# A change to a kernel

A Trainium2 kernel in raw Bass. Each change is traced through the code before it is run; then its result is given, and at the end why.

## The inputs

From the reference program:

~~~python
D_MODEL = 1024
BATCH = 1
SEQ = 256
DEPTH = 2
D_FF = 2816
FFN_HALF = 0.5
DN_HEAD_DIM = 128
DN_HEADS = D_MODEL // 128
DN_WIDTH = DN_HEADS * DN_HEAD_DIM
DN_CONV = 4
DN_CHUNK = 64
SB_HEAD_DIM = 128
SB_HEADS = D_MODEL // 128
SB_WIDTH = SB_HEADS * SB_HEAD_DIM
SB_BLOCK = 128
IN_SIZES = (3 * DN_WIDTH, DN_WIDTH, DN_HEADS, DN_HEADS, SB_WIDTH, SB_WIDTH, SB_WIDTH, D_MODEL, D_MODEL)
N_IN = 4 * DN_WIDTH + 2 * DN_HEADS + 3 * SB_WIDTH + 2 * D_MODEL
RMS_EPS = 1e-6
L2_EPS = 1e-6
CHUNK = 64
Q_BLOCK = 128
HEAD_DIM = 64
NORM_EPS = 1e-6
A_HEADS = 4
A_W = A_HEADS * HEAD_DIM
A_LEFT_CHUNKS = 8
A_MAX_REL = 128
B_HEADS = 4
B_Q_LORA = 256
B_KV_LORA = 128
B_NOPE = 64
B_ROPE = 32
B_V = 64
ROPE_THETA = 10000.0
C_HEADS = 4
C_W = C_HEADS * HEAD_DIM
FORGET_BIAS_MEAN = 3.0
CONV_CH = 256
CONV_K = 31
N_BRANCH = 4
BRANCH_W = 256
D_FF_2 = 4 * D_MODEL
IN_COLS = sum(IN_SPLITS)
_drawn_inputs = setup_inputs
def setup_inputs(seed=0):
    out = dict(first_inputs(seed))
    for name, value in second_inputs(seed + 1).items():
        if name != "x":
            out[name + "_2"] = value
    return out
def setup_inputs(seed=0):
    import zlib
    import numpy as np
    out = dict(_drawn_inputs(seed))
    spreads = {}
    factors = {'b_gate_2': 8.0,
     'rel_bias_2': 3.882,
     'g_q_lat_2': 8.0,
     'g_kv_lat_2': 7.959,
     'b_dw_2': 3.899,
     'g_conv_ln_2': 2.877,
     'b_conv_ln_2': 8.0}
    for name, (base, spread) in spreads.items():
        noise = np.random.default_rng([zlib.crc32(name.encode()), seed]).standard_normal(out[name].shape)
        drawn = base * np.exp(spread * noise) if base else spread * noise
        out[name] = __import__('jax').numpy.asarray(drawn.astype(out[name].dtype))
    for name, factor in factors.items():
        out[name] = (out[name] * factor).astype(out[name].dtype)
    return out
~~~

## The kernel

This version passes the check below. Parts that the changes do not touch are left out, as marked.

~~~python
import math
from contextlib import ExitStack
import concourse.bass as bass
from concourse import mybir
F32 = mybir.dt.float32
F32R = mybir.dt.float32r
I32 = mybir.dt.int32
ALU = mybir.AluOpType
ACT = mybir.ActivationFunctionType
AX = mybir.AxisListType
P = 128
D = 1024
T = 256
TT = T // P
KC = D // P
# ... lines 16 to 41 left out
    def __init__(self, sem, per, start=0):
        self.sem, self.per, self.start = sem, per, start
# ... lines 44 to 47 left out
def constants():
# ... lines 49 to 51 left out
    parts = {"ident": r == c, "ones": np.ones((P, P)), "le": r <= c, "ge": r >= c}
# ... lines 53 to 64 left out
def constants_2():
# ... lines 66 to 76 left out
    parts = {"ones2": np.ones((P, T)), "causal": np.where(r > c, MASKED, 0.0),
             "turn": turn, "freq": freq, "flip": r + c == P - 1,
             "even": i[:, None] % 32 == 0, "odd": i[:, None] % 32 == 1}
    at, where = 0, {}
    for name, a in parts.items():
        where[name] = (at, at + a.shape[1])
        at += a.shape[1]
    return where, np.concatenate([a.astype(np.float32) for a in parts.values()], axis=1)
CONST_AT, CONSTANTS = constants()
CONST2_AT, CONSTANTS2 = constants_2()
def hybrid_stack_kernel(nc, d, out):
    ctx = ExitStack()
    with ctx:
        def sb(name, shape, dt=F32):
            return ctx.enter_context(nc.sbuf_tensor(name, shape, dt))
        def sem(name):
            return ctx.enter_context(nc.semaphore(name))
        bank = [ctx.enter_context(nc.psum_tensor(f"bank{i}", [P, 512], F32)) for i in range(8)]
        raw = [sb(f"raw{s}", [P, UNIT]) for s in range(SLOTS)]
        whi = [sb(f"whi{s}", [P, UNIT], F32R) for s in range(SLOTS)]
        wlo = [sb(f"wlo{s}", [P, UNIT], F32R) for s in range(SLOTS)]
        x = sb("x", [P, TT, D])
        xhi = sb("xhi", [P, KC, T], F32R)
        xlo = sb("xlo", [P, KC, T], F32R)
        yhi = sb("yhi", [P, KC, T], F32R)
        ylo = sb("ylo", [P, KC, T], F32R)
        table = sb("table", [P, CONSTANTS.shape[1]])
        def const(name):
# ... lines 105 to 110 stand in the diff
        cols = sb("cols", [P, NV])
        conv_w = sb("conv_w", [P, DEPTH * 96])
        dt_bias = sb("dt_bias", [P, DEPTH * HEADS])
        a_log = sb("a_log", [P, DEPTH * HEADS])
        sumsq = sb("sumsq", [P, 4])
        lnv = sb("lnv", [P, TT])
        rstd = sb("rstd", [P, TT])
        arena = sb("arena", [P, ARENA])
        gate_bias = sb("gate_bias", [P, DEPTH * 32])
        dw = sb("dw", [P, DEPTH * 62])
        b_forget = sb("b_forget", [P, DEPTH * 4])
        rotary = sb("rotary", [96, 2 * T])
        rows = arena[:, 4096:4224]
        gate_rows = arena[0:DEPTH * 32, 4608:4736]
        dw_rows = arena[0:DEPTH * 62, 4736:4864]
        ext = arena[0:DEPTH * 4, 4864:5248]
        positions = arena[64:96, 5248:5504].bitcast(I32)
        angle, turns, angle_tmp = [arena[64:96, 5504 + i * 256:5760 + i * 256] for i in range(3)]
        bias_rows = nc.dram_tensor("bias_rows", [DEPTH * 4, 384], F32, kind="Internal")
        def bias_by_row(l):
            return bass.AP(tensor=bias_rows, offset=l * 4 * 384 + 1, ap=[[1, P], [384, 4], [1, T]])
        conv_rows = arena[0:96, 4352:4608].rearrange("p (l n) -> p l n", l=DEPTH)
        pre = [sb(f"pre{i}", [P, 2, T + 3]) for i in range(2)]
        small = sb("small", [P, 256])
        later_keys = sb("later_keys", [P, 384])
        ba_w = (sb("ba_raw", [P, KC, 16]), sb("ba_hi", [P, KC, 16], F32R), sb("ba_lo", [P, KC, 16], F32R))
# ... lines 137 to 139 left out
        hhi = [yhi[:, 2 * i:2 * i + 2, :] for i in range(2)]
        hlo = [ylo[:, 2 * i:2 * i + 2, :] for i in range(2)]
# ... lines 142 to 207 left out
        def split_hi(e, n):
# ... lines 209 to 211 left out
            e.activation(whi[s][:], raw[s][:], ACT.Copy).then_inc(hi_done[s], 1)
        def split_hi_half(e, n, i):
# ... lines 214 to 217 left out
            up = e.activation(whi[s][:, part], raw[s][:, part], ACT.Copy)
            if i:
                up.then_inc(hi_done[s], 1)
        def split_lo(e, n):
# ... lines 222 to 224 left out
            e.tensor_tensor(wlo[s][:], raw[s][:], whi[s][:].bitcast(F32), ALU.subtract).then_inc(lo_done[s], 1)
# ... lines 226 to 296 left out
        def rstd_act(e, j, between=None):
            e.wait_ge(x_early, 2 * j + 1)
            e.activation(xn[:, 0, :], x[:, 0, :], ACT.Square, accum_out=sumsq[:, 0:1]).then_inc(sumsq_done, 1)
# ... lines 300 to 304 left out
            e.activation(xn[:, 1, 0:512], x[:, 1, 0:512], ACT.Square, accum_out=sumsq[:, 1:2]).then_inc(sumsq_done, 1)
# ... lines 306 to 310 left out
            e.activation(xn[:, 1, 512:], x[:, 1, 512:], ACT.Square, accum_out=sumsq[:, 3:4]).then_inc(sumsq_done, 1)
# ... lines 312 to 319 left out
        def xhi_act(e, j, gain):
            for c in range(KC):
                e.wait_ge(xt_done, j * KC + (c + 1))
                e.activation(xhi[:, c, :], tp[c], ACT.Copy, scale=gain(c)).then_inc(xhi_done, 1)
# ... lines 324 to 331 left out
        def xlo_dve(e, j, gain):
            for c in range(KC):
                e.wait_ge(xhi_done, j * KC + (c + 1))
                e.scalar_tensor_tensor(xlo[:, c, :], tp[c], gain(c), xhi[:, c, :].bitcast(F32),
                                       ALU.mult, ALU.subtract).then_inc(xlo_done, 1)
# ... lines 337 to 427 left out
        def ffn1_act(e, l, r0, u0, j, f, gain):
# ... lines 429 to 452 left out
            def split_h(i):
# ... lines 454 to 457 left out
                e.activation(hhi[i % 2].rearrange("p c t -> p (c t)"), hbuf, ACT.Copy).then_inc(hhi_done, 1)
# ... lines 459 to 494 left out
        def ffn1_dve(e, l, r0, u0, j, f, gain):
# ... lines 496 to 508 left out
            def log_sigmoid_of_gate(i):
                n = f * FF1_BLOCKS + i
                e.wait_ge(ln_gate, n + 1)
                e.scalar_tensor_tensor(eg, gate_of(i)[:], 0.0, eg, ALU.min, ALU.subtract).then_inc(log_sigmoid, 1)
# ... lines 513 to 521 left out
            def split_h(i):
                e.wait_ge(hhi_done, f * FF1_BLOCKS + i + 1)
                e.tensor_tensor(hlo[i % 2].rearrange("p c t -> p (c t)"), hbuf,
                                hhi[i % 2].rearrange("p c t -> p (c t)").bitcast(F32), ALU.subtract).then_inc(hlo_done, 1)
            split_lo(e, unit(r0, u0 + 2))
            for i in range(FF1_BLOCKS):
                if i:
                    split_lo(e, unit(r0, u0 + 3 * i + 1))
                log_sigmoid_of_gate(i)
                split_lo(e, unit(r0, u0 + (3 * i + 2 if i else 3)))
                gate_h(i)
                if 0 < i < FF1_BLOCKS - 1:
                    split_lo(e, unit(r0, u0 + 3 * i + 3))
                split_h(i)
                if first and i == 0:
                    setup_dve(e)
            if first:
                tables_dve(e)
            split_lo(e, unit(r0, u0 + U_FFN1))
            border_dve(e, unit(r0, u0 + 32), 0.5, j)
        KINDS = ("q", "k", "v", "sq", "sk", "sv", "z")
        KIND_COL = (0, D, 2 * D, 4 * D + 16, 5 * D + 16, 6 * D + 16, 3 * D)
        GATE_A_COL, GATE_B_COL = 7 * D + 16, 8 * D + 16
        BA_COL = 4 * D
        IN1 = (("sk", 0), ("sq", 0), ("q", 0), ("sv", 0), ("sk", 1), ("q", 1), ("sq", 1), ("sv", 1), ("q", 2), ("sk", 2),
               ("sq", 2), ("q", 3), ("sv", 2), ("sk", 3), ("k", 0), ("sq", 3), ("sv", 3), ("k", 1), ("k", 2), ("z", 0),
               ("k", 3), ("z", 1), ("v", 0), ("z", 2), ("v", 1), ("z", 3), ("v", 2), ("v", 3))
        N1 = len(IN1)
        CONV = [n for n in range(N1) if IN1[n][0] in ("q", "k", "v")]
        PLAIN = [n for n in range(N1) if n not in CONV]
        SILU = [n for n in range(N1) if IN1[n][0] in ("q", "k", "v", "z")]
        NORM = [n for n in range(N1) if IN1[n][0] in ("q", "k", "sq", "sk")]
        HEAD_AT = (6, 8, 11, 13, 15, 17, 20, 22)
        TAIL = 2
        PAIRS = 8
        feat = [arena[:, k * 2048:(k + 1) * 2048].rearrange("p (h t) -> p h t", t=T) for k in (0, 1, 2, 4, 5)]
        qT, kT, vT, sqT, skT = feat
        zT = arena[:, 6144:8192].rearrange("p (h t) -> p h t", t=T)
        sv = arena[:, 12288:14336].rearrange("p (t n) -> p t n", t=TT)
# ... lines 561 to 566 stand in the diff
            a = 8192 + (j * GROUPS + g) * 512
            return arena[:, a:a + 512].rearrange("p (i n) -> p i n", i=4)
        Ab, Mb, Lb, Ub, Tb = [[dbuf(g, j) for g in range(GROUPS)] for j in range(5)]
        egb = [arena[:, 18464 + g * 256:18464 + (g + 1) * 256].rearrange("p (i n) -> p i n", i=2) for g in range(GROUPS)]
        T_blocks = arena[:, 16384:18432].rearrange("p (b c) -> p b c", c=BLK)
        M_blocks = arena[:, 10240:12288].rearrange("p (b c) -> p b c", c=BLK)
        small_l, small_t, small_o = [arena[:, a:a + n] for a, n in ((10240, 256), (10496, 256), (10752, 64))]
        quarter = [p[:, :, 3:3 + T] for p in pre]
        merged = arena[:, 8192:10240].rearrange("p (c t) -> p c t", t=T)
        sgms = [arena[:, a:a + 512].rearrange("p (h t) -> p h t", h=2) for a in (10240, 11264)]
        ba_turn = sg[0][0:16, 0:T]
        ytmp = arena[:, 10752:11264].rearrange("p (h t) -> p h t", h=2)
        ba, bt, bu, beta, gg, cum, ebg = [small[:, i * 32:(i + 1) * 32] for i in range(7)]
        ekd = small[:, 224:232]
        glast = small[:, 232:240]
        ba_raw, ba_hi, ba_lo = ba_w
        def ev(name, per):
            return Event(sem(name), per)
        ba_in = ev("ba_in", 1)
        V = {n: ev(n, p) for n, p in dict(
# ... lines 587 to 593 stand in the diff
            attn_done=4, m_ready=4, gathered=1, l_compact=1, t_first=1, t_outer=14, t_step=14, spread=4, scattered=4, t_kept_v=2,
            t_kept_s=2, m_product=12, w_kept=12, tu_product=16, tu_done=16,
            kv_turned=4, k_scaled=4, v_scaled=4, uw_product=4, u_kept=4, w_copied=4, s_product=4, s_kept=4,
            ws_product=4, v_new=4, q_decayed=4, od_product=4, od_squared=4, od_sum=4, od_ln=4, od_r=4, od_norm=4,
            od_gated=4, oa_hi=4, oa_lo=4,
            p_abs=8, p_exp=8, p_ln=8, p_min=8, p_sigmoid=8, p_scaled=8, p_merged=8, m_hi=4, m_lo=4).items()}
        V["ba_lo_done"].start = 1
        def mix1_unit(r0, u0, n):
            return unit(r0, u0 + n)
        def mix1_sync(e, l, r0, u0):
            w = d["w_in"]
            def columns(w, c):
                return w[l, :, c:c + 256].rearrange("(c p) n -> p c n", p=P)
            e.wait_ge(V["ba_lo_done"].sem, 1 + l)
            e.dma_start(ba_raw[:], w[l, :, BA_COL:BA_COL + 16].rearrange("(c p) n -> p c n", p=P)).then_inc(ba_in.sem, 16)
            for n in range(N1):
                kind, g = IN1[n]
                load_unit(e, unit(r0, u0 + n), columns(w, KIND_COL[KINDS.index(kind)] + g * 256), as_in, True)
            for k, (gc, wb) in enumerate(((GATE_B_COL, d["w_branch_b"]), (GATE_A_COL, d["w_branch_a"]))):
                for g in range(4):
                    n = N1 + 8 * k + 2 * g
                    load_unit(e, unit(r0, u0 + n), columns(w, gc + g * 256), as_in)
                    load_unit(e, unit(r0, u0 + n + 1), columns(wb, g * 256), as_in)
            for g in range(4):
                load_unit(e, unit(r0, u0 + 44 + g),
                          d["w_out"][l, g * 256:(g + 1) * 256, :].rearrange("(c p) n -> p c n", p=P), as_out)
# ... lines 620 to 631 left out
        def head_at(n, after):
            return HEAD_AT.index(n - after) if n - after in HEAD_AT else None
        def mix1_pe(e, l, r0, u0, j):
            norm_pe(e, j)
            e.wait_ge(*V["ba_hi_done"](l))
            e.wait_ge(*V["ba_lo_done"](l))
            for c in range(KC):
                chunk_ready(e, j, c)
                mm = product3(e, bank[4][0:16, 0:T], ba_hi[:, c, :], ba_lo[:, c, :], xhi[:, c, :], xlo[:, c, :],
                              c == 0, c == KC - 1)
            mm.then_inc(V["ba_product"].sem, 1)
            for n in range(N1 + TAIL):
                if n < N1:
                    if n >= 2:
                        kept_unit(e, l, n - 2)
                    if IN1[n][0] == "sv":
                        row_unit(e, unit(r0, u0 + n), bank[n % 2], xhi, xlo)
                    else:
                        feature_product(e, unit(r0, u0 + n), bank[n % 2], xhi, xlo)
                if n == 1:
                    e.wait_ge(*V["ba_copied"](l))
                    e.sem_inc(tensor_waited)
                    for t in range(TT):
                        mm = e.transpose(bank[4][:, t * 16:(t + 1) * 16], ba_turn[:, t * P:(t + 1) * P], ident[0:16, 0:16])
                    mm.then_inc(V["ba_turned"].sem, 1)
                if n == 4:
                    e.wait_ge(*V["g_done"](l))
# ... lines 659 to 668 stand in the diff
                    stick_out_pe(e, l, head_at(n, 2))
                if head_at(n, 0) is not None:
                    stick_scores_pe(e, l, head_at(n, 0))
            mix1_delta_pe(e, l, r0, u0)
            for n in range(2, PAIRS):
                pair_gate_pe(e, l, r0, u0, n)
                pair_branch_pe(e, l, r0, u0, n)
            e.wait_ge(*V["od_gated"](l, GROUPS - 1))
            part = [(xhi[:, 2 * g:2 * g + 2, :], xlo[:, 2 * g:2 * g + 2, :]) for g in range(4)]
            for g in range(2):
                e.wait_ge(*V["m_lo"](l, g))
                row_product(e, unit(r0, u0 + 44 + g), *part[g], g == 0)
            e.wait_ge(*V["m_lo"](l, 2))
            last_rows(e, unit(r0, u0 + 46), part[2], unit(r0, u0 + 47), part[3], lambda: e.wait_ge(*V["m_lo"](l, 3)))
        def pair_gate_pe(e, l, r0, u0, n):
            if n == 1:
                e.wait_ge(*V["l_done"](l, place(2)))
            elif 2 <= n < 4:
                e.wait_ge(*V["od_r"](l, 2 * n - 4))
            elif n >= 4:
                e.wait_ge(*V["p_scaled"](l, n - 2))
            feature_product(e, unit(r0, u0 + N1 + 2 * n), gate_bank(n), xhi, xlo)
        def pair_branch_pe(e, l, r0, u0, n):
            if n < 2:
                e.wait_ge(*V["l_done"](l, place(2 * n + 1)))
            elif n < 4:
# ... lines 695 to 697 left out
            feature_product(e, unit(r0, u0 + N1 + 2 * n + 1), branch_out_bank(n), yhi, ylo)
# ... lines 699 to 702 left out
        def kept_unit(e, l, n):
            if n in CONV:
                e.wait_ge(*V["pre_copied"](l, CONV.index(n)))
            else:
                e.wait_ge(*V["kept"](l, PLAIN.index(n)))
        def norm_input(e, l, n):
            if n in SILU:
                e.wait_ge(*V["silu"](l, SILU.index(n)))
            else:
                e.wait_ge(*V["kept"](l, PLAIN.index(n)))
# ... lines 713 to 715 left out
        def home(n):
            kind, g = IN1[n]
            return HOME[KINDS.index(kind)][:, 2 * g:2 * g + 2, :].rearrange("p h t -> p (h t)")
        def silu_log_act(e, l, n):
            m = SILU.index(n)
            if n in CONV:
                e.wait_ge(*V["tap"](l, CONV.index(n) * 4 + 3))
            else:
                e.wait_ge(*V["kept"](l, PLAIN.index(n)))
            if m >= 2:
                e.wait_ge(*V["silu"](l, m - 2))
            e.activation(sg[m % 2], home(n), ACT.Abs).then_inc(V["s_abs"].sem, 1)
# ... lines 728 to 731 left out
        def silu_exp_act(e, l, n):
            m = SILU.index(n)
            e.wait_ge(*V["s_min"](l, m))
            e.activation(sg[m % 2], sg[m % 2], ACT.Exp).then_inc(V["s_sigmoid"].sem, 1)
        def silu_min_dve(e, l, n):
            m = SILU.index(n)
            e.wait_ge(*V["s_ln"](l, m))
            e.scalar_tensor_tensor(sg[m % 2], home(n), 0.0, sg[m % 2], ALU.min, ALU.subtract).then_inc(V["s_min"].sem, 1)
        def silu_pool(e, l, n):
            m = SILU.index(n)
            e.wait_ge(*V["s_sigmoid"](l, m))
            e.tensor_tensor(home(n), home(n), sg[m % 2], ALU.mult).then_inc(V["silu"].sem, 1)
        def keep_unit_act(e, l, r0, u0, n):
            kind, g = IN1[n]
            wait_unit(e, r0, u0, n)
            if n in CONV:
                i = CONV.index(n)
                if i >= 2:
                    e.wait_ge(*V["tap"](l, (i - 2) * 4 + 3))
                e.activation(pre[i % 2][:, :, 3:3 + T], b2(n % 2), ACT.Copy).then_inc(V["pre_copied"].sem, 1)
            elif kind == "sv":
                e.activation(sv[:, :, g * 256:(g + 1) * 256], b2(n % 2), ACT.Copy).then_inc(V["kept"].sem, 1)
            else:
                e.activation(home(n), bank[n % 2][:], ACT.Copy).then_inc(V["kept"].sem, 1)
        def mix1_act(e, l, r0, u0, j):
            split_hi(e, unit(r0, u0))
# ... lines 758 to 763 stand in the diff
                    stick_softplus_act(e, l, head_at(n, 1))
                if n == N1 - 1:
                    keep_unit_act(e, l, r0, u0, n)
                if n + 2 <= N1 + 1:
                    split_hi(e, unit(r0, u0 + n + 2))
                if n == 0:
                    e.wait_ge(*V["ba_product"](l))
                    e.activation(ba_turn, bank[4][0:16, 0:T], ACT.Copy).then_inc(V["ba_copied"].sem, 1)
                if n - 1 in SILU and n < N1 - 1:
                    silu_log_act(e, l, n - 1)
                if head_at(n, 3) is not None:
                    stick_keep_act(e, l, head_at(n, 3))
                if n == 5:
                    small_act_2(e, l)
                if n < N1 - 1:
                    keep_unit_act(e, l, r0, u0, n)
                if n == N1 - 1:
                    silu_log_act(e, l, n - 1)
                if n == 2:
                    small_act_1(e, l)
                if head_at(n, 1) is not None:
                    stick_weights_act(e, l, head_at(n, 1))
                if n - 2 in NORM:
                    m = NORM.index(n - 2)
                    norm_input(e, l, n - 2)
# ... lines 789 to 794 stand in the diff
                    e.wait_ge(*V["square_sum"](l, m))
                    if m >= 2:
                        e.wait_ge(*V["normed"](l, m - 2))
                    e.activation(rr[m % 2], bank[2 + m % 2][:], ACT.Ln, bias=eps, scale=1.0 / P if kind[0] == "s" else 1.0)\
                     .then_inc(V["ln_sum"].sem, 1)
                    e.wait_ge(*V["ln_sum"](l, m))
                    bias = ln_scale if kind in ("q", "sq") else 0.0
                    e.activation(rr[m % 2], rr[m % 2], ACT.Exp, scale=-0.5, bias=bias).then_inc(V["rnorm"].sem, 1)
                if n - 1 in SILU and n < N1:
                    silu_exp_act(e, l, n - 1)
            mix1_delta_act(e, l, r0, u0)
            for n in range(2, PAIRS):
                for i in (0, 1):
                    m = N1 + 2 * n + i + 2
                    if N1 + 7 <= m < U_MIX1:
                        split_hi(e, unit(r0, u0 + m))
                    if i == 0:
                        pair_gate_act(e, l, r0, u0, n)
                    else:
                        pair_sigmoid_act(e, l, n)
                    if n == PAIRS - 1 and i == 0:
                        merged_hi_act(e, l, r0, u0, 0)
                if n == 3:
                    oa_act(e, l, r0, u0)
            for g in range(1, 4):
                merged_hi_act(e, l, r0, u0, g)
            split_hi(e, unit(r0, u0 + 46))
            split_hi(e, unit(r0, u0 + 47))
        def merged_hi_act(e, l, r0, u0, g):
            e.wait_ge(*V["p_merged"](l, 4 + g))
            wait_unit(e, r0, u0, 42)
            e.activation(xhi[:, 2 * g:2 * g + 2, :], merged[:, 2 * g:2 * g + 2, :], ACT.Copy).then_inc(V["m_hi"].sem, 1)
        def merged_lo_dve(e, l, g):
            e.wait_ge(*V["m_hi"](l, g))
            e.tensor_tensor(xlo[:, 2 * g:2 * g + 2, :], merged[:, 2 * g:2 * g + 2, :],
                            xhi[:, 2 * g:2 * g + 2, :].bitcast(F32), ALU.subtract).then_inc(V["m_lo"].sem, 1)
# ... lines 831 to 849 left out
        def oa_act(e, l, r0, u0):
            wait_unit(e, r0, u0, N1 + 7)
            for g in range(GROUPS):
                e.wait_ge(*V["od_gated"](l, g))
                e.activation(yhi[:, 2 * g:2 * g + 2, :], qT[:, 2 * g:2 * g + 2, :], ACT.Copy).then_inc(V["oa_hi"].sem, 1)
        def mix1_dve(e, l, r0, u0, j):
            e.wait_ge(*V["ba_hi_done"](l))
            e.tensor_tensor(ba_lo[:], ba_raw[:], ba_hi[:].bitcast(F32), ALU.subtract).then_inc(V["ba_lo_done"].sem, 1)
            xlo_dve(e, j, lambda c: col("mix_norm", l, c))
            split_lo(e, unit(r0, u0 + 1))
            for n in range(N1 + TAIL):
                if n - 5 in NORM:
                    m = NORM.index(n - 5)
                    kind, g = IN1[n - 5]
                    e.wait_ge(*V["rnorm"](l, m))
                    h = home(n - 5)
                    if kind in ("q", "k"):
                        e.tensor_tensor(h, h, rr[m % 2], ALU.mult).then_inc(V["normed"].sem, 1)
                    else:
                        e.scalar_tensor_tensor(h, h, col("sb_q_norm" if kind == "sq" else "sb_k_norm", l), rr[m % 2],
                                               ALU.mult, ALU.mult).then_inc(V["normed"].sem, 1)
# ... lines 871 to 884 left out
                if n in CONV:
                    kind, g = IN1[n]
                    i, k = CONV.index(n), KINDS.index(kind)
# ... lines 888 to 908 left out
            for n in range(2, PAIRS):
# ... lines 910 to 920 left out
                if n == 3:
                    for g in range(GROUPS):
                        e.wait_ge(*V["oa_hi"](l, g))
                        e.tensor_tensor(ylo[:, 2 * g:2 * g + 2, :], qT[:, 2 * g:2 * g + 2, :],
                                        yhi[:, 2 * g:2 * g + 2, :].bitcast(F32), ALU.subtract).then_inc(V["oa_lo"].sem, 1)
# ... lines 926 to 933 left out
        def pair_min_dve(e, l, n):
            e.wait_ge(*V["p_ln"](l, n))
            e.scalar_tensor_tensor(gate_home(n), halves_of(gate_bank(n)), 0.0, gate_home(n), ALU.min, ALU.subtract)\
# ... lines 937 to 958 left out
        def small_act_1(e, l):
            e.wait_ge(*V["ba_turned"](l))
            e.activation(ba, bank[4][:, 0:32], ACT.Copy).then_inc(V["ba_kept"].sem, 1)
# ... lines 962 to 988 left out
        def small_act_2(e, l):
            e.wait_ge(*V["cum_product"](l))
            e.activation(cum[:, 0:16], bank[7][:, 0:16], ACT.Copy).then_inc(V["cum_kept"].sem, 1)
# ... lines 992 to 996 left out
        def stick_scores_pe(e, l, h):
            zb = bank[4 + h % 2]
            for kind in ("sq", "sk"):
                e.wait_ge(*V["normed"](l, NORM.index(IN1.index((kind, h // 2)))))
# ... lines 1001 to 1005 left out
        def stick_sums_pe(e, l, g):
# ... lines 1007 to 1010 left out
            e.matmul(R[:, 128:256], ones, sp[:, 256:384], start=False, stop=True, skip_group_check=True)
            e.matmul(R[:, 256:384], ge, sp[:, 256:384], start=True, stop=True, skip_group_check=True)\
             .then_inc(V["r_product"].sem, 1)
        def stick_out_pe(e, l, g):
            w = att[g % 2][2]
            e.wait_ge(*V["w_exp"](l, g))
            e.wait_ge(*V["kept"](l, PLAIN.index(IN1.index(("sv", g // 2)))))
# ... lines 1018 to 1022 left out
            e.matmul(o[:, 0:256], sv[:, 0, g * P:(g + 1) * P], w[:, 0:256], start=True, stop=False,
                     skip_group_check=True)
            e.matmul(o[:, 128:256], sv[:, 1, g * P:(g + 1) * P], w[:, 256:384], start=False, stop=True,
                     skip_group_check=True).then_inc(V["o_product"].sem, 1)
        def stick_masked_dve(e, l, h):
            if l == 0 and h == 0:
                e.wait_ge(consts, CONSTS + 2)
            e.wait_ge(*V["z_product"](l, h))
            if h >= 2:
                e.wait_ge(*V["w_exp"](l, h - 2))
            e.tensor_tensor(att[h % 2][0], bank[4 + h % 2][:, 0:384], later_keys[:], ALU.add).then_inc(V["z_kept"].sem, 1)
        def stick_softplus_act(e, l, h):
            z, sp, w = att[h % 2]
            e.wait_ge(*V["z_kept"](l, h))
            if h >= 2:
                e.wait_ge(*V["r_product"](l, h - 2))
            e.activation(sp, z, ACT.Abs).then_inc(V["z_abs"].sem, 1)
            e.wait_ge(*V["z_abs"](l, h))
            e.activation(sp, sp, ACT.Exp, scale=-1.0).then_inc(V["z_exp"].sem, 1)
            e.wait_ge(*V["z_exp"](l, h))
            e.activation(sp, sp, ACT.Ln, bias=one).then_inc(V["z_ln"].sem, 1)
        def stick_weights_act(e, l, g):
            z, sp, w = att[g % 2]
            e.wait_ge(*V["z_minus"](l, g))
            if g >= 2:
                e.wait_ge(*V["o_product"](l, g - 2))
            e.activation(w, z, ACT.Exp).then_inc(V["w_exp"].sem, 1)
        def stick_keep_act(e, l, g):
            e.wait_ge(*V["o_product"](l, g))
            e.activation(yhi[:, g, :], bank[6 + g % 2][:, 0:256], ACT.Copy).then_inc(V["o_hi"].sem, 1)
        def stick_softplus_dve(e, l, h):
            z, sp, w = att[h % 2]
            e.wait_ge(*V["z_ln"](l, h))
            e.scalar_tensor_tensor(sp, z, 0.0, sp, ALU.max, ALU.add).then_inc(V["softplus"].sem, 1)
        def stick_minus_dve(e, l, g):
            z, sp, w = att[g % 2]
            e.wait_ge(*V["r_product"](l, g))
            e.tensor_tensor(z, z, bank[4 + g % 2][:, 0:384], ALU.subtract).then_inc(V["z_minus"].sem, 1)
        def stick_keep_dve(e, l, g):
            e.wait_ge(*V["o_hi"](l, g))
            e.tensor_tensor(ylo[:, g, :], bank[6 + g % 2][:, 0:256], yhi[:, g, :].bitcast(F32), ALU.subtract)\
             .then_inc(V["o_lo"].sem, 1)
        def finish_waits(e):
            e.sem_inc(pool_waited)
        def tile_col(a, g, i):
            c = (i % 2) * 8 + 2 * g + i // 2
            return a[:, c:c + 1]
        def halves(a, s, both):
            b = 1 << s
            return a.rearrange("p (k o b) -> p k o b", o=2, b=b) if both else a.rearrange("p (k b) -> p k b", b=b)
        def kk_pe(e, g):
            for i in range(4):
                h, t = 2 * g + i // 2, i % 2 * P
                mm = e.matmul(b4(4 + g)[:, i, :], kT[:, h, t:t + P], kT[:, h, t:t + P], start=True, stop=True)
            mm.then_inc(V["kk"].sem, 1)
        KK_ORDER = (1, 2, 3, 0)
        def place(g):
            return KK_ORDER.index(g)
        def mix1_delta_pe(e, l, r0, u0):
# ... lines 1082 to 1090 left out
            e.wait_ge(*V["normed"](l, len(NORM) - 1))
# ... lines 1092 to 1185 left out
            for g in range(GROUPS):
                e.wait_ge(*V["od_squared"](l, g))
                e.matmul(bank[4 + g][:], ones, Mb[g].rearrange("p i n -> p (i n)"), start=True, stop=True)\
# ... lines 1189 to 1195 left out
        def mix1_delta_act(e, l, r0, u0):
# ... lines 1197 to 1217 left out
            e.activation(small_l, bank[0][:, 0:256], ACT.Copy).then_inc(V["l_compact"].sem, 1)
            split_hi(e, unit(r0, u0 + N1 + 4))
            pair_gate_act(e, l, r0, u0, 1)
            for b in (2, 3):
                e.wait_ge(*V["scattered"](l, b))
                e.activation(T_blocks[:, :, 4 * b:4 * b + 4], b4(b).rearrange("p c k -> p k c"), ACT.Copy)\
# ... lines 1224 to 1227 left out
            for g in range(GROUPS):
                e.wait_ge(*V["kv_turned"](l, g))
                e.wait_ge(*V["ebg_done"](l))
                for i in range(4):
                    e.activation(Mb[g][:, i, :], b4(g)[:, i, :], ACT.Copy, scale=tile_col(ebg, g, i))
                e.wait_ge(*V["ekd_done"](l, g))
                for hh in range(2):
                    up = e.activation(vT[:, 2 * g, hh * P:(hh + 1) * P], b4(g)[:, 2 * hh, :], ACT.Copy,
                                      scale=ekd[:, 2 * g + hh:2 * g + hh + 1])
                up.then_inc(V["k_scaled"].sem, 1)
            for g in range(GROUPS):
                e.wait_ge(*V["uw_product"](l, g))
                e.activation(kT[:, 2 * g, :], bank[4 + g][:, 0:256], ACT.Copy).then_inc(V["w_copied"].sem, 1)
            for g in range(GROUPS):
                e.wait_ge(*V["s_product"](l, g))
                e.activation(kT[:, 2 * g + 1, :], bank[4 + g][:, 256:512], ACT.Copy).then_inc(V["s_kept"].sem, 1)
            for g in range(GROUPS):
                e.wait_ge(*V["od_product"](l, g))
                e.activation(flat(Mb[g]), bank[g][:], ACT.Square).then_inc(V["od_squared"].sem, 1)
# ... lines 1247 to 1256 left out
        def blocks_dve(e, l):
            L, Tc = [a.rearrange("p (c r) -> p c r", c=BLK) for a in (small_l, small_t)]
            e.wait_ge(*V["l_compact"](l))
            e.tensor_tensor(small_t, const("eye"), small_l, ALU.subtract).then_inc(V["t_first"].sem, 1)
            e.wait_ge(*V["t_first"](l))
            for j in range(1, BLK - 1):
# ... lines 1263 to 1269 left out
                e.tensor_tensor(Tc[:, 0:j, j + 1:BLK], Tc[:, 0:j, j + 1:BLK], o, ALU.subtract).then_inc(V["t_step"].sem, 1)
# ... lines 1271 to 1278 left out
        def mix1_delta_dve(e, l, r0, u0):
            def keep_last(g):
                e.wait_ge(*V["g_rows"](l, g))
                e.wait_ge(*V["x_abs"](l, g))
                for hh in range(2):
                    up = e.tensor_tensor(glast[:, 2 * g + hh:2 * g + hh + 1], b4(g)[:, 2 * hh, P - 1:P],
                                         tile_col(cum, g, 2 * hh), ALU.subtract)
# ... lines 1286 to 1317 left out
            for s in range(LOW, LEVELS):
# ... lines 1319 to 1322 left out
                for g in range(GROUPS):
                    e.wait_ge(*V["tu_product"](l, (s - LOW) * 4 + 4 + g))
                    if s < LEVELS - 1:
                        t = pairs(Tb[g], s)[:, :, :, 0, :]
                        e.tensor_tensor(t, t, packed(b4(4 + g), s), ALU.subtract)
                    u = pairs(Ub[g], s)[:, :, :, 1, :]
                    e.tensor_tensor(u, u, packed(b4(g), s), ALU.subtract).then_inc(V["tu_done"].sem, 1)
                if s < LEVELS - 1:
                    split_lo(e, unit(r0, u0 + N1 + 1 + s))
            for g in range(GROUPS):
                e.wait_ge(*V["kv_turned"](l, g))
                for i in range(4):
                    up = e.tensor_scalar(Tb[g][:, i, :], b4(4 + g)[:, i, :], tile_col(beta, g, i), None, ALU.mult)
                up.then_inc(V["v_scaled"].sem, 1)
            for g in range(GROUPS):
                e.wait_ge(*V["uw_product"](l, g))
                e.tensor_copy(flat(Lb[g]), bank[g][:]).then_inc(V["u_kept"].sem, 1)
            for g in range(GROUPS):
                e.wait_ge(*V["ws_product"](l, g))
                e.wait_ge(*V["u_kept"](l, g))
                e.tensor_tensor(vT[:, 2 * g + 1, :].rearrange("p (h n) -> p h n", h=2), Lb[g][:, 1:4:2, :],
                                b4(4 + g)[:, 0:2, :], ALU.subtract).then_inc(V["v_new"].sem, 1)
            for g in range(GROUPS):
                e.wait_ge(*V["od_r"](l, g))
                o = qT[:, 2 * g:2 * g + 2, :].rearrange("p h t -> p (h t)")
                e.scalar_tensor_tensor(o, bank[g][:], col("dn_out_norm", l), flat(Tb[g]), ALU.mult, ALU.mult)\
                 .then_inc(V["od_norm"].sem, 1)
        def mix1_pool(e, l):
            def mask_decay(g):
                e.wait_ge(*V["decay"](l, g))
                e.tensor_tensor(Ab[g], Mb[g], le.unsqueeze(1).to_broadcast([P, 4, P]), ALU.mult)\
                 .then_inc(V["a_mask"].sem, 1)
# ... lines 1355 to 1360 stand in the diff
                if g == 3:
                    mask_decay(g)
                e.wait_ge(*V["l_done"](l, place(g)))
                e.wait_ge(*V["a_mask"](l, g))
                finish_waits(e)
                e.tensor_tensor(Mb[g], Lb[g], const("below").unsqueeze(1).to_broadcast([P, 4, P]), ALU.mult)\
                 .then_inc(V["m_ready"].sem, 1)
            silu_pool(e, l, N1 - 1)
            for g in range(GROUPS):
                e.wait_ge(*V["egb_done"](l, g))
                e.wait_ge(*V["qk"](l, g))
                q2 = qT[:, 2 * g:2 * g + 2, P:T]
                e.tensor_tensor(q2, q2, egb[g], ALU.mult).then_inc(V["q_decayed"].sem, 1)
            for g in range(GROUPS):
                e.wait_ge(*V["od_norm"](l, g))
                o = qT[:, 2 * g:2 * g + 2, :]
                e.tensor_tensor(o, o, zT[:, 2 * g:2 * g + 2, :], ALU.mult).then_inc(V["od_gated"].sem, 1)
        IN2 = ("bq", "bkv", "dval", "dgate", "aq", "ak", "av", "cq", "ck", "cv")
        IN2_COL = {"aq": 0, "ak": 256, "av": 512, "bq": 768, "bkv": 1024, "cq": 1184, "ck": 1440, "cv": 1696,
                   "dval": 1956, "dgate": 2212}
        CF_COL = 1952
        G2, B2, O2 = 10, 26, 30
        HD = 64
        H2 = 4
        ATT = 12
# ... lines 1386 to 1484 left out
        def sums_pe(e, l):
# ... lines 1486 to 1488 left out
            e.matmul(bank[4][:, P:T], forget[:, 0, :], ones, start=True, stop=False)
# ... lines 1490 to 1517 left out
        def mix2_pe(e, l, r0, u0, j):
# ... lines 1519 to 1526 left out
            for n in range(B2):
# ... lines 1528 to 1551 left out
                if n == 2:
                    e.wait_ge(*W["lat_sq"](l, 1))
                    e.wait_ge(*W["cf_kept"](l))
                    e.matmul(bank[2][:, 0:T], ones, lat_sq[0][:, 0:T], start=True, stop=False)
                    e.matmul(bank[2][:, 0:T], ones, lat_sq[0][:, T:2 * T], start=False, stop=True)
                    e.matmul(bank[2][:, T:2 * T], ones, lat_sq[1][:, 0:T], start=True, stop=True).then_inc(W["lat_sum"].sem, 1)
# ... lines 1558 to 1575 left out
                if n == MEAN_AT:
                    e.wait_ge(*W["tap"](l, CONV_K - 1))
                    e.wait_ge(*W["rope_done"](l, 1))
                    e.matmul(bank[4][:, 0:T], ones, cy[:, 0:T], start=True, stop=False)
                    e.matmul(bank[4][:, 0:T], ones, cy[:, T:2 * T], start=False, stop=True).then_inc(W["mean"].sem, 1)
                if n == MEAN_AT + 2:
                    e.wait_ge(*W["c_sq"](l))
                    e.matmul(bank[4][:, 0:T], ones, csq[:, 0:T], start=True, stop=False)
                    e.matmul(bank[4][:, 0:T], ones, csq[:, T:2 * T], start=False, stop=True).then_inc(W["c_var"].sem, 1)
            for q in range(4):
                s, _ = unit(r0, u0 + B2 + q)
                split_ready(e, unit(r0, u0 + B2 + q))
                for n in range(4):
# ... lines 1589 to 1600 left out
                    for b in range(2):
                        for c in range(2):
                            k = 2 * n + c
                            mm = product3(e, o[:, b * T:(b + 1) * T], as_in(whi[s])[:, k, b * P:(b + 1) * P],
                                          as_in(wlo[s])[:, k, b * P:(b + 1) * P], yhi[:, k, :], ylo[:, k, :],
# ... lines 1606 to 1670 left out
                     skip_group_check=True).then_inc(W["o_product"].sem, 1)
# ... lines 1672 to 1679 left out
        def mix2_act(e, l, r0, u0, j):
            split_hi(e, unit(r0, u0))
            e.wait_ge(small_in, l * 64 + 64)
            e.activation(cf_hi, cf_raw, ACT.Copy).then_inc(W["cf_hi"].sem, 1)
            norm_act(e, j, lambda c: col("g_mix_2", l, c), unit(r0, u0 + 1))
            for n in range(O2 + 2):
# ... lines 1686 to 1688 left out
                if g >= 0:
# ... lines 1690 to 1692 left out
                    e.activation(xhi[:, 2 * g:2 * g + 2, :], merged2[:, 2 * g:2 * g + 2, :], ACT.Copy)\
# ... lines 1694 to 1696 left out
                if n == 0:
                    e.wait_ge(*W["cf_product"](l))
                    e.activation(cf_turn, bank[4][0:H2, 0:T], ACT.Copy).then_inc(W["cf_copied"].sem, 1)
                if n == 2:
                    e.wait_ge(*W["cf_turned"](l))
                    e.activation(cfy, bank[2][:, 0:8], ACT.Copy).then_inc(W["cf_kept"].sem, 1)
                    e.wait_ge(*W["kept"](l, 1))
                    e.activation(lat_sq[0], bqlat.rearrange("p c t -> p (c t)"), ACT.Square).then_inc(W["lat_sq"].sem, 1)
                    e.activation(lat_sq[1][:, 0:T], bkv[:, 0, :], ACT.Square).then_inc(W["lat_sq"].sem, 1)
# ... lines 1706 to 1715 left out
                if i is not None:
# ... lines 1717 to 1719 left out
                    e.activation(PTb[i % 2], bank[2][:, 0:384], ACT.Copy).then_inc(W["pt_kept"].sem, 1)
# ... lines 1721 to 1731 left out
                if p is not None:
                    e.wait_ge(*W["o_product"](l, 2 * p + 1))
                    e.activation(yhi[:, p, :], value2(2 * p)[:, 0:T], ACT.Copy).then_inc(W["o_hi"].sem, 1)
# ... lines 1735 to 1754 left out
                if n == MEAN_AT + 2:
                    e.wait_ge(*W["centred"](l))
                    e.activation(csq, cy, ACT.Square).then_inc(W["c_sq"].sem, 1)
# ... lines 1758 to 1772 left out
                if n == MEAN_AT + 6:
                    e.wait_ge(*W["c_out"](l))
                    e.activation(yhi[:, 6:8, :].rearrange("p c t -> p (c t)"), cy, ACT.Copy).then_inc(W["c_hi"].sem, 1)
# ... lines 1776 to 1783 left out
        def keep_unit2_act(e, l, r0, u0, n):
# ... lines 1785 to 1793 left out
            elif IN2[n] == "dval":
                e.wait_ge(*W["pads"](l))
                e.activation(dpad[:, :, CONV_K - 1:], b2(n % 2), ACT.Copy).then_inc(W["kept"].sem, 1)
            elif IN2[n] == "dgate":
                e.activation(dgate, src, ACT.Copy).then_inc(W["kept"].sem, 1)
            else:
                dst = KEEP2[IN2[n]].rearrange("p c t -> p (c t)")
                e.activation(dst, src, ACT.Copy, scale=0.125 if IN2[n] in ("aq", "cq") else 1.0).then_inc(W["kept"].sem, 1)
        def keep_up_act(e, l):
            e.wait_ge(*W["up_product"](l, 0))
            for i in range(2):
                up = e.activation(bqh[0:96, 2 * i:2 * i + 2, :],
                                  bank[3 + i][0:96, :].rearrange("p (h t) -> p h t", h=2), ACT.Copy)
# ... lines 1807 to 1809 left out
            for i in range(2):
                up = e.activation(bkh[0:HD, 2 * i:2 * i + 2, :],
                                  bank[5 + i][0:HD, :].rearrange("p (h t) -> p h t", h=2), ACT.Copy)
            up.then_inc(W["up_kept"].sem, 1)
            e.wait_ge(*W["v_product"](l))
            e.activation(bv.rearrange("p t n -> p (t n)"), bank[7][:], ACT.Copy).then_inc(W["v_kept"].sem, 1)
# ... lines 1816 to 1838 left out
        def mix2_dve(e, l, r0, u0, j):
            e.wait_ge(*W["cf_hi"](l))
            e.tensor_tensor(cf_lo, cf_raw, cf_hi.bitcast(F32), ALU.subtract).then_inc(W["cf_lo"].sem, 1)
# ... lines 1842 to 1844 left out
            for n in range(O2 + 2):
                k = chain(n, 1)
                if k is not None:
                    e.wait_ge(*W["g_ln"](l, k))
                    e.scalar_tensor_tensor(gates[:, k, :], gates[:, k, :], 0.0, gtmp[k % 2], ALU.min, ALU.subtract)\
# ... lines 1850 to 1875 left out
                if p is not None:
                    e.wait_ge(*W["o_hi"](l, p))
                    e.tensor_tensor(ylo[:, p, :], value2(2 * p)[:, 0:T], yhi[:, p, :].bitcast(F32), ALU.subtract)\
# ... lines 1879 to 1882 left out
                if g >= 0:
                    e.wait_ge(*W["m_hi"](l, g))
                    e.tensor_tensor(xlo[:, 2 * g:2 * g + 2, :], merged2[:, 2 * g:2 * g + 2, :],
                                    xhi[:, 2 * g:2 * g + 2, :].bitcast(F32), ALU.subtract).then_inc(W["m_lo"].sem, 1)
# ... lines 1887 to 1900 left out
                if n == 5:
                    e.wait_ge(*W["cf_ln"](l))
                    e.scalar_tensor_tensor(lf, cfy, 0.0, cfe, ALU.min, ALU.subtract).then_inc(W["lf"].sem, 1)
                    e.wait_ge(*W["d_ln"](l))
                    e.scalar_tensor_tensor(rtmp2, dgate, 0.0, rtmp2, ALU.min, ALU.subtract).then_inc(W["d_min"].sem, 1)
# ... lines 1906 to 1928 left out
                if n == MEAN_AT + 5:
                    e.wait_ge(*W["c_l"](l))
                    e.scalar_tensor_tensor(csq, cy, 0.0, csq, ALU.min, ALU.subtract).then_inc(W["c_min"].sem, 1)
                if n == MEAN_AT + 6:
                    e.wait_ge(*W["c_hi"](l))
                    e.tensor_tensor(ylo[:, 6:8, :].rearrange("p c t -> p (c t)"), cy,
                                    yhi[:, 6:8, :].rearrange("p c t -> p (c t)").bitcast(F32), ALU.subtract)\
# ... lines 1936 to 1971 left out
        def mix2_pool(e, l, j):
            e.wait_ge(x_new, 1 + j)
            finish_waits(e)
# ... lines 1975 to 1977 left out
            finish_waits(e)
# ... lines 1979 to 1981 left out
            finish_waits(e)
# ... lines 1983 to 1985 left out
            finish_waits(e)
# ... lines 1987 to 1991 left out
            finish_waits(e)
# ... lines 1993 to 1996 left out
            for q in range(4):
                m = merged2[:, 2 * q:2 * q + 2, :].rearrange("p c t -> p (c t)")
                for n in range(1, 4):
# ... lines 2000 to 2002 left out
                    finish_waits(e)
# ... lines 2004 to 2038 left out
        def ffn2_act(e, l, r0, u0, j):
            split_hi(e, unit(r0, u0))
            norm_act(e, j, lambda c: col("g_ffn_2", l, c), unit(r0, u0 + 1))
            def square(i):
# ... lines 2043 to 2045 left out
                e.activation(hbuf, eg, ACT.Square).then_inc(W["square"].sem, 1)
            def split_h(i):
# ... lines 2048 to 2051 left out
                e.activation(hhi[i % 2].rearrange("p c t -> p (c t)"), hbuf, ACT.Copy).then_inc(W["h_hi"].sem, 1)
# ... lines 2053 to 2060 left out
        def ffn2_dve(e, l, r0, u0, j):
# ... lines 2062 to 2069 left out
            def split_h(i):
                e.wait_ge(*W["h_hi"](l, i))
                e.tensor_tensor(hlo[i % 2].rearrange("p c t -> p (c t)"), hbuf,
                                hhi[i % 2].rearrange("p c t -> p (c t)").bitcast(F32), ALU.subtract)\
# ... lines 2074 to 2116 left out
        def _(e):
# ... lines 2118 to 2127 left out
            finish_waits(e)
# ... lines 2129 to 2204 left out
~~~

## The check

Each version is built for the chip and then run in the instruction-level simulator with its race detector on. The run must end, and the outputs must be finite and agree with the reference within bounds. A version can fail by a data race, a semaphore race, a deadlock, NaN or inf, wrong values, a read of memory that it has not written, or a refusal by the build. The simulator fills memory that was never written with NaN and refuses most reads of bytes that still belong to an earlier tile.

## Change 1, to the kernel above

~~~diff
--- before.py
+++ after.py
@@ -105,6 +105,7 @@
             a, b = CONST_AT[name]
             return table[:, a:b]
         ident, ones, le, ge = const("ident"), const("ones"), const("le"), const("ge")
+        ones_r = sb("ones_r", [P, P], F32R)
         const_cols = sb("const_cols", [P, 4])
         eps, one, ln_scale, half_pi = [const_cols[:, i:i + 1] for i in range(4)]
         NV = 104
@@ -561,6 +562,8 @@
         HOME = [qT, kT, vT, sqT, skT, None, zT]
         sg = [arena[:, 14336 + i * 512:14848 + i * 512] for i in range(2)]
         sqr = [arena[:, 15360 + i * 512:15872 + i * 512] for i in range(2)]
+        sqh = [yhi[:, 4 + 2 * i:6 + 2 * i, :].rearrange("p c t -> p (c t)") for i in range(2)]
+        sql = [ylo[:, 4 + 2 * i:6 + 2 * i, :].rearrange("p c t -> p (c t)") for i in range(2)]
         rr = [arena[:, 16384 + i * 512:16896 + i * 512] for i in range(2)]
         att = [[arena[:, 17408 + (i * 3 + j) * 384:17792 + (i * 3 + j) * 384] for j in range(3)] for i in range(2)]
         def dbuf(g, j):
@@ -587,7 +590,7 @@
             ba_hi_done=1, ba_lo_done=1, ba_product=1, ba_copied=1, ba_turned=1, ba_kept=1, exp_b=1, one_b=1, beta_done=1, a_shift=1, abs_a=1,
             exp_a=1, ln_a=1, softplus_a=1, exp_alog=1, g_done=1, cum_product=1, cum_kept=1, exp_cum=1, ebg_done=1,
             pre_copied=12, tap=48, kept=16, s_abs=16, s_exp=16, s_ln=16, s_min=16, s_sigmoid=16, silu=16,
-            squared=16, square_sum=16, ln_sum=16, rnorm=16, normed=16,
+            squared=16, square_hi=16, square_lo=16, ones_rounded=1, square_sum=16, ln_sum=16, rnorm=16, normed=16,
             z_product=8, z_kept=8, z_abs=8, z_exp=8, z_ln=8, softplus=8, r_product=8, z_minus=8,
             w_exp=8, o_product=8, o_hi=8, o_lo=8,
             g_rows=4, x_abs=4, glast_kept=4, ekd_done=4, egb_done=4, kk=4, qk=4, decay=4, a_mask=4, l_done=4,
@@ -659,10 +662,14 @@
                     e.matmul(bank[7][:, 0:16], le, gg[:, 0:16], start=True, stop=True).then_inc(V["cum_product"].sem, 1)
                 if n - 3 in NORM:
                     m = NORM.index(n - 3)
-                    e.wait_ge(*V["squared"](l, m))
+                    if l == 0 and m == 0:
+                        e.wait_ge(*V["ones_rounded"](l))
+                    e.wait_ge(*V["square_hi"](l, m))
+                    e.wait_ge(*V["square_lo"](l, m))
                     if m >= 2:
                         e.wait_ge(*V["ln_sum"](l, m - 2))
-                    e.matmul(bank[2 + m % 2][:], ones, sqr[m % 2], start=True, stop=True).then_inc(V["square_sum"].sem, 1)
+                    e.matmul(bank[2 + m % 2][:], ones_r[:], sqh[m % 2], start=True, stop=False)
+                    e.matmul(bank[2 + m % 2][:], ones_r[:], sql[m % 2], start=False, stop=True).then_inc(V["square_sum"].sem, 1)
                 if head_at(n, 1) is not None:
                     stick_sums_pe(e, l, head_at(n, 1))
                 if head_at(n, 2) is not None:
@@ -758,6 +765,7 @@
             e.wait_ge(ba_in.sem, l * 16 + 16)
             e.wait_ge(multiplied[(u0 - 4) % SLOTS], r0 + (u0 - 4) // SLOTS + 1)
             e.activation(ba_hi[:], ba_raw[:], ACT.Copy).then_inc(V["ba_hi_done"].sem, 1)
+            e.activation(ones_r[:], ones, ACT.Copy).then_inc(V["ones_rounded"].sem, 1)
             norm_act(e, j, lambda c: col("mix_norm", l, c), unit(r0, u0 + 1))
             for n in range(N1 + TAIL):
                 if head_at(n, 1) is not None:
@@ -789,6 +797,7 @@
                     if m >= 2:
                         e.wait_ge(*V["square_sum"](l, m - 2))
                     e.activation(sqr[m % 2], home(n - 2), ACT.Square).then_inc(V["squared"].sem, 1)
+                    e.activation(sqh[m % 2], home(n - 2), ACT.Square).then_inc(V["square_hi"].sem, 1)
                 if n - 4 in NORM:
                     m = NORM.index(n - 4)
                     kind, g = IN1[n - 4]
@@ -1355,6 +1364,13 @@
             for n in range(N1 + TAIL):
                 if n - 1 in SILU and n < N1:
                     silu_pool(e, l, n - 1)
+                if n - 2 in NORM:
+                    m = NORM.index(n - 2)
+                    e.wait_ge(*V["squared"](l, m))
+                    e.wait_ge(*V["square_hi"](l, m))
+                    finish_waits(e)
+                    e.tensor_tensor(sql[m % 2], sqr[m % 2], sqh[m % 2].bitcast(F32), ALU.subtract)\
+                     .then_inc(V["square_lo"].sem, 1)
             for g in (0, 1, 2):
                 mask_decay(g)
             for g in KK_ORDER:
~~~

### Trace

1. The diff, hunk by hunk.
   - `ones_r`: new SBUF tensor [128,128] F32R, 512 bytes per partition.
   - `sqh[i]`, `sql[i]`: views of `yhi` and `ylo`. i=0 is chunks 4:6, i=1 is chunks 6:8, each flattened to [128,512].
   - New semaphores `square_hi` (16), `square_lo` (16), `ones_rounded` (1).
   - PE: the square-sum matmul in `bank[2 + m % 2]` becomes two F32R matmuls. The wait on `squared` becomes waits on `square_hi` and `square_lo`, with `ones_rounded` once.
   - ACT: one rounding copy of `ones` per layer, and a second Square per norm unit into `sqh`.
   - Pool: a subtraction into `sql` per norm unit, in trip n-2.

2. Trip numbers. `IN1` gives NORM = 0,1,2,4,5,6,8,9,10,11,13,14,15,17,18,20, which is 16 entries and agrees with `squared=16`. ACT writes `sqh[m % 2]` in trip NORM[m]+2: m=0 in trip 2, m=7 (n=9) in trip 11, m=12 (n=15) in trip 17, m=13 (n=17) in trip 19, m=14 (n=18) in trip 20, m=15 (n=20) in trip 22. PE sums m in trip NORM[m]+3, and Pool subtracts in trip NORM[m]+2. All of these fall below N1+TAIL = 30.

3. Is every new operand legal? The Squares write F32R on ScalarE from SBUF. Pool reads `sqr`, reads `sqh` bitcast to F32 and writes `sql`, all in SBUF, so the rule that GpSimd cannot touch PSUM is not met. The two matmuls write 512 fp32 columns, exactly one 2 KiB bank, with start then stop. `rearrange("p c t -> p (c t)")` covers two adjacent chunks of 256, which is contiguous. `ones_r` adds 512 bytes; the total cannot be formed because `ARENA`, `UNIT` and `SLOTS` are left out.

4. Can the new waits deadlock? PE trip n needs `square_lo` of unit n-3, from Pool trip n-1. That Pool trip first runs `silu_pool(e, l, n - 2)`, which needs `s_sigmoid` from `silu_exp_act` at the end of ACT trip n-1. ACT trip n-1 keeps unit n-1, a product PE issued in its trip n-1, and its `square_sum` wait for unit n-5 is served in PE trip n-2. Among the printed lines every wait points to an earlier trip, so no cycle shows.

5. Reuse within the pair. ACT's Squares for m+2 follow `e.wait_ge(*V["square_sum"](l, m - 2))`, whose matmuls followed `square_hi` and `square_lo` of the same slot. Pool has therefore finished reading `sqr` and `sqh`, and its write of `sql` for m+2 waits on `squared(m+2)`, later still. Between units of the norm itself the slots are ordered.

6. `ones_r`: written on ACT in each layer. For l=0 PE waits on `ones_rounded`, which orders the first read. In l=1 PE waits on `square_hi`, issued later on ACT, and on `square_lo`. ACT's queue is strict FIFO, so the waited increment on the later Square, `square_hi`, covers the copy too. The many ACT waits between the copy and `square_hi(1, 0)` include chains through PE and DVE. None printed names `ones_rounded`, and for this order none has to; the bytes rewritten are identical.

7. Who else uses `yhi` and `ylo` chunks 4 to 7 in this loop? `stick_keep_act` holds `e.activation(yhi[:, g, :], bank[6 + g % 2][:, 0:256], ACT.Copy)`, and `stick_keep_dve` writes `ylo[:, g, :]` from `yhi[:, g, :]`, for g = 0..7. ACT calls the first under `head_at(n, 3)` with HEAD_AT = (6,8,11,13,15,17,20,22). Heads 0 to 3 land in trips 9, 11, 14, 16 and use chunks 0 to 3, apart from the scratch. Heads 4, 5, 6, 7 land in trips 18, 20, 23, 25 and use chunks 4, 5, 6, 7. The scratch is still live until PE's sum for m=15 in trip 23, so the lifetimes overlap.

8. First overlap: m=12 with head 4. ACT trip 17 writes squares to `yhi[:, 4:6]`. PE reads them in trip 18, after the unit product and after `square_lo(12)`. ACT trip 18 then calls `stick_keep_act(4)`, which waits only on `o_product(4)`. That increment comes from `stick_out_pe` in PE trip 17 (`head_at(n, 2)`, 15+2), before the trip-18 sum is issued. Does something earlier in ACT trip 18 wait for the sum? `stick_softplus_act(5)` waits on `z_kept(5)`, fed by scores issued at the end of PE trip 17, and on `r_product(3)`. `split_hi` of unit 20 has omitted waits, but a free-slot wait concerns units already multiplied and a load. `square_sum(12)` is awaited on ACT only for `ln_sum`, in trip 19, and by m=14's Square in trip 20. So ACT may overwrite chunk 4 while PE or Pool still reads the squares, with no printed order between them.

9. Second overlap: m=14 with heads 4 and 5. In ACT trip 20 `stick_keep_act(5)` writes `yhi[:, 5, :]` and signals `o_hi`. Later in the same trip the Square for m=14 writes all of `yhi[:, 4:6, :]`. Its waits are `norm_input` (silu of unit 18) and `square_sum(12)`; neither is `o_lo(4)` or `o_lo(5)`. DVE's `stick_keep_dve(5)` starts at `o_hi(5)` and reads that same chunk, so ACT's write races DVE's read. Pool's `sql[0]` likewise writes `ylo[:, 4:6]` against DVE's write of `ylo[:, 5, :]`.

10. Values on even a lucky schedule: heads 4 and 5 are already stored when m=14's squares cover them, and nothing stores them again. `pair_branch_pe` then multiplies `yhi`, `ylo` as the stick output, so half the upper heads would be squares. Heads 6 and 7 (trips 23, 25) are written after m=15's Square in trip 22, but head 6 can overwrite chunk 6 before PE's m=15 sum in trip 23, the shape of step 8.

11. Weighing. The scratch takes over buffers that the stick heads fill in the same loop. Wrong values are certain if the run reaches the end. The unordered accesses of steps 8 and 9 come earlier, in trips 18 to 20 of the first layer, and the race detector looks at ordering, not at luck. The forecast is a data race on `yhi`/`ylo` chunks 4 to 7, with wrong values as the fallback.

Verdict before the run: it fails with a data race (chance of passing: 3 in 100).

### Result

The version failed with a data race.

~~~text
RaceCondition: Single-core race (core 0)
WRITE(yhi) without proper synchronization with prior op READ(yhi) which is PE instruction #2358, but this WRITE is only synchronized with PE instructions through #2309.
Prior Instruction I-12188 :  PE Matmult wait:S[ln_sum]>=11 out=[dt.float32@bank2_set:[[512, 128], [1, 512]]] in=[dt.float32r@yhi_set+1024:[[2048, 128], [1, 512]], dt.float32r@ones_r_set:[[128, 128], [1, 128]]] start_tensor_calc=True stop_tensor_calc=False tile_size=(128, 128) tile_position=(0, 0) 
Current Instruction I-2029 : ACT Activation wait:S[o_product]>=5 out=[dt.float32r@yhi_set+1024:[[2048, 128], [1, 256]]] in=[dt.float32@bank6_set:[[512, 128], [1, 256]], 0, 1, 0] func=ActivationFunctionType.Copy  update:S[o_hi]++1
~~~

## Trying a fix

Step 8 found it: at `o_product` 5, head 4's ACT store into `yhi` +1024 is not ordered after PE's m=12 read, `ln_sum` 11. Step 9's overlap also needs mending. Scratch confined to chunks 6:8 leaves heads 4 and 5 alone; reuse and head 6 then need `square_sum` waits.

~~~diff
--- before.py
+++ after.py
@@ -563,6 +563,6 @@
         sg = [arena[:, 14336 + i * 512:14848 + i * 512] for i in range(2)]
         sqr = [arena[:, 15360 + i * 512:15872 + i * 512] for i in range(2)]
-        sqh = [yhi[:, 4 + 2 * i:6 + 2 * i, :].rearrange("p c t -> p (c t)") for i in range(2)]
-        sql = [ylo[:, 4 + 2 * i:6 + 2 * i, :].rearrange("p c t -> p (c t)") for i in range(2)]
+        sqh = [yhi[:, 6:8, :].rearrange("p c t -> p (c t)") for i in range(2)]
+        sql = [ylo[:, 6:8, :].rearrange("p c t -> p (c t)") for i in range(2)]
         rr = [arena[:, 16384 + i * 512:16896 + i * 512] for i in range(2)]
         att = [[arena[:, 17408 + (i * 3 + j) * 384:17792 + (i * 3 + j) * 384] for j in range(3)] for i in range(2)]
@@ -795,6 +795,6 @@
                     m = NORM.index(n - 2)
                     norm_input(e, l, n - 2)
-                    if m >= 2:
-                        e.wait_ge(*V["square_sum"](l, m - 2))
+                    if m >= 1:
+                        e.wait_ge(*V["square_sum"](l, m - 1))
                     e.activation(sqr[m % 2], home(n - 2), ACT.Square).then_inc(V["squared"].sem, 1)
                     e.activation(sqh[m % 2], home(n - 2), ACT.Square).then_inc(V["square_hi"].sem, 1)
@@ -1059,4 +1059,6 @@
         def stick_keep_act(e, l, g):
             e.wait_ge(*V["o_product"](l, g))
+            if g == 6:
+                e.wait_ge(*V["square_sum"](l, len(NORM) - 1))
             e.activation(yhi[:, g, :], bank[6 + g % 2][:, 0:256], ACT.Copy).then_inc(V["o_hi"].sem, 1)
         def stick_softplus_dve(e, l, h):
~~~

Each Square now follows the preceding sum, and head 6's store follows sum 15; `o_hi` carries that order to DVE's `ylo` store. Consecutive norms make ACT wait on PE's same trip, but its product is already awaited and `square_lo` comes from Pool's previous trip. Head 6 likewise waits within trip 23. The left-out DVE split order is the main deadlock risk; accuracy with rounded squares is a smaller one. No space is added. Chance of passing: 82 in 100.

The patched version passed the check.

The check reported no race and no deadlock; the patched version was not run on a chip. The patch cures the fault and keeps the split for all 16 units. It gives up the second scratch slot, so the Squares of every unit but the first wait for the preceding sum. The Square into `sqr`, still two slots, needs no such wait: the wait could move below that Square, a form that was not run. Head 6's wait stands before `keep_unit_act` in ACT trip 23, so there, unlike at the Squares, the product of unit 23 is not yet awaited. The left-out DVE order was flagged as a risk, and the check accepted it.

## Why change 1 failed

The message shows a missing order, not that the store really overtook the read: `o_product` 5 is signalled in PE trip 17, and the m = 12 read comes in trip 18. The rule comes from the code and the message: a wait by itself covers nothing issued after the increment that it counts. Before the change the squares stayed in `sqr`, outside `yhi`, so `o_product` was enough for the store.

A chip would be harmed too (not run): the Trainium skill, in "Trainium Architecture — The Big Picture", calls unsynchronised concurrent access to the same memory a real hazard, and m = 14's Square overwrites stored heads 4 and 5.

The trace in hindsight. The forecast was right, and by the right cause; step 8 decided it. Step 1 misplaces Pool's subtraction: it is for unit n-2 and runs in trip n, as step 2 has it. One sentence of step 4 is too strong: not every printed wait points to an earlier trip, since Pool in trip n waits on `squared` and `square_hi` of unit n-2, which ACT signals in its own trip n. Its conclusion that no cycle shows is not harmed, because those Squares wait on nothing that Pool or PE does later. Steps 9 and 10 named further faults: m = 14's Square over heads 4 and 5, and head 6 over the scratch of m = 15. No run shows them. In the patched version the first is gone because the scratch lies in chunks 6 and 7 alone, and the second because head 6 waits for the last sum. Step 9 leans on left-out call sites for `stick_keep_dve`. The order of step 6 for `ones_r` in layer 1, by the wait on the later `square_hi`, is unchanged in the patched version, and the check accepted it. Step 8 left `split_hi`'s omitted waits open; the message settles that they gave no order.

To carry over. When scratch is placed in a buffer that the same loop later fills piece by piece, compare the trip of the last scratch read with the trip of the first store into each piece, and check that the store is ordered after that read, by its own wait or by an earlier one.
